# A change to a kernel

A Trainium2 kernel in Tile. Each change is traced through the code before it is run; then its result is given, and at the end why.

## The inputs

From the reference program:

~~~python
D_MODEL = 1024
BATCH = 1
SEQ = 512
DEPTH = 2
GRID_W = 64
CTX_LEN = 256
HEAD_DIM = 64
CONV_W = 512
CONV_K = 31
NA_HEADS = 8
NA_W = NA_HEADS * HEAD_DIM
NA_KH_MAX = 8
NA_KW = 16
NA_QCW = 16
NA_KCW = 32
NA_NCB = GRID_W // NA_QCW
GQA_Q_HEADS = 8
GQA_KV_HEADS = 2
GQA_Q_W = GQA_Q_HEADS * HEAD_DIM
GQA_KV_W = GQA_KV_HEADS * HEAD_DIM
Q_BLOCK = 128
N_BRANCH = 3
FFN_HIDDEN = ((8 * D_MODEL + 767) // 768) * 256
ROPE_THETA = 10000.0
EPS = 1e-6
NEG = -1e30
IN_SPLITS = (2 * CONV_W, NA_W, NA_W, NA_W, GQA_Q_W, GQA_KV_W, GQA_KV_W, N_BRANCH * D_MODEL)
IN_WIDTH = sum(IN_SPLITS)
kernel_name = "hybrid_conv_natten_gqa_diffusion_trunk"
_drawn_inputs = setup_inputs
def setup_inputs(seed: int = 0) -> dict:
    key = jax.random.key(seed)
    ks = jax.random.split(key, 23)
    L, D = DEPTH, D_MODEL
    def nrm(k, shape, s):
        return jax.random.normal(k, shape, jnp.float32) * s
    return {
        "x": nrm(ks[0], (BATCH, SEQ, D), 1.0),
        "c": nrm(ks[1], (BATCH, D), 1.0),
        "ctx": nrm(ks[2], (BATCH, CTX_LEN, D), 1.0),
        "c_ctx": nrm(ks[3], (D,), 1.0),
        "w_mod": nrm(ks[4], (L, D, 6 * D), 0.5 * D ** -0.5),
        "b_mod": nrm(ks[5], (L, 6 * D), 0.01),
        "norm1_g": 1.0 + nrm(ks[6], (L, D), 0.05),
        "norm2_g": 1.0 + nrm(ks[7], (L, D), 0.05),
        "w_in": nrm(ks[8], (L, D, IN_WIDTH), D ** -0.5),
        "conv_w": nrm(ks[9], (L, CONV_K, CONV_W), CONV_K ** -0.5),
        "conv_b": nrm(ks[10], (L, CONV_W), 0.01),
        "conv_ln_g": 1.0 + nrm(ks[11], (L, CONV_W), 0.05),
        "conv_ln_b": nrm(ks[12], (L, CONV_W), 0.01),
        "w_conv_out": nrm(ks[13], (L, CONV_W, D), CONV_W ** -0.5),
        "na_rpb": nrm(ks[14], (L, NA_HEADS, 2 * NA_KH_MAX - 1, 2 * NA_KW - 1), 0.1),
        "w_na_out": nrm(ks[15], (L, NA_W, D), NA_W ** -0.5),
        "q_norm_g": 1.0 + nrm(ks[16], (L, HEAD_DIM), 0.05),
        "k_norm_g": 1.0 + nrm(ks[17], (L, HEAD_DIM), 0.05),
        "w_gqa_out": nrm(ks[18], (L, GQA_Q_W, D), GQA_Q_W ** -0.5),
        "w_out": nrm(ks[19], (L, D, D), D ** -0.5),
        "w_ffn_in": nrm(ks[20], (L, D, 2 * FFN_HIDDEN), D ** -0.5),
        "w_ffn_out": nrm(ks[21], (L, FFN_HIDDEN, D), FFN_HIDDEN ** -0.5),
        "final_g": 1.0 + nrm(ks[22], (D,), 0.05),
    }
def setup_inputs(seed=0):
    import zlib
    import numpy as np
    out = dict(_drawn_inputs(seed))
    spreads = {}
    factors = {'b_mod': 4.298,
     'norm1_g': 6.256,
     'conv_b': 8.0,
     'conv_ln_g': 6.424,
     'conv_ln_b': 8.0,
     'na_rpb': 8.0,
     'q_norm_g': 8.0,
     'k_norm_g': 8.0}
    for name, (base, spread) in spreads.items():
        noise = np.random.default_rng([zlib.crc32(name.encode()), seed]).standard_normal(out[name].shape)
        drawn = base * np.exp(spread * noise) if base else spread * noise
        out[name] = __import__('jax').numpy.asarray(drawn.astype(out[name].dtype))
    for name, factor in factors.items():
        out[name] = (out[name] * factor).astype(out[name].dtype)
    return out
~~~

## The kernel

This version passes the check below. Parts that the changes do not touch are left out, as marked.

~~~python
from contextlib import ExitStack
import concourse.bass as bass
import concourse.tile as tile
from concourse import mybir
from concourse._compat import with_exitstack
from concourse.masks import make_identity
F32 = mybir.dt.float32
F32R = mybir.dt.float32r
AF = mybir.ActivationFunctionType
ALU = mybir.AluOpType
AX = mybir.AxisListType
PSUM = bass.MemoryType.PSUM
DRAM = bass.MemoryType.DRAM
PE = mybir.EngineType.PE
SP = mybir.EngineType.SP
P = 128
DEPTH = 2
D = 1024
KT = D // P
SEQ = 512
CTX = 256
TOK = SEQ + CTX
EPS = 1e-6
NEG = -1e30
NPRE = 3
SKEW = 3
NHID = 22
HID_CHUNKS = ((0, 8), (8, 7), (15, 7))
TAPS = 31
PAD = 15
TUNE = dict(nu=31, hid=14, ahead=0, ps=(3, 2, 2, 1), rb=2, pre=(10, 10, 15, 15), ub=6, mp=False, bgp=1.2, gp=(4, 4, 4, 4), wb=3)
V_N1, V_N2, V_CB, V_LG, V_LB, V_CW, V_BM = 0, 8, 16, 20, 24, 28, 152
V_LAYER = 200
V_FINAL = DEPTH * V_LAYER
NVEC = V_FINAL + 8
def f32(ap):
    return ap.bitcast(F32)
@with_exitstack
def trunk(es: ExitStack, tc: tile.TileContext, xin, cvec, vecs, gq, rope, wmod_s, wmod_r, w_in, w_gqa,
          rpb, w_br, w_out, w_fi, w_fo, out):
    nc = tc.nc
    act, dve, pool, pe, dma = nc.scalar, nc.vector, nc.gpsimd, nc.tensor, nc.sync
    cp = es.enter_context(tc.tile_pool(name="const", bufs=1))
    mp = es.enter_context(tc.tile_pool(name="main", bufs=1))
    dp = es.enter_context(tc.tile_pool(name="spill", bufs=1, space=DRAM))
    pp = es.enter_context(tc.tile_pool(name="psum", bufs=1, space=PSUM))
    NU = TUNE["nu"]
    def unit(name, dt=F32):
        return mp.tile([P, TOK], dt, tag="u", bufs=NU, name=name)
    def wide(name, dt=F32):
        return mp.tile([P, 816], dt, tag="U", bufs=6, name=name)
    def small(name, n):
        return mp.tile([P, n], F32, tag="sm%d" % n, bufs=8, name=name)
    PS_BUFS = dict(zip(("mm", "s", "t", "o"), TUNE["ps"]))
    def psum(tag, name):
        return pp.tile([P, 512], F32, tag=tag, bufs=PS_BUFS[tag], name=name)
    turn = [0]
    def psum_any(name):
        turn[0] += 1
        return psum(("mm", "s", "mm", "s", "s")[turn[0] % 5], name)
    ident = cp.tile([P, P], F32, name="ident")
    make_identity(nc, ident)
    ones = cp.tile([P, P], F32, name="ones")
    dve.memset(ones, 1.0)
    mhalf = cp.tile([P, 24], F32, name="mhalf")
    dve.memset(mhalf, -0.5)
    cT = cp.tile([P, KT, 2], F32, name="cT")
    dma.dma_start(cT, cvec)
    vec = cp.tile([P, NVEC], F32, name="vec")
    dma.dma_start(vec, vecs)
    cs = cp.tile([P, KT, 2], F32, name="cs")
    cth = cp.tile([P, KT, 2], F32, name="cth")
    act.activation(cth, cT, AF.Tanh, scale=0.5)
    dve.tensor_scalar(cth, cth, 0.5, 0.5, ALU.mult, ALU.add)
    dve.tensor_mul(cs, cth, cT)
    cs4 = cp.tile([P, KT, 4], F32R, name="cs4")
    dve.tensor_copy(cs4[:, :, 0:2], cs)
    dve.tensor_sub(cs4[:, :, 2:4], cs, f32(cs4[:, :, 0:2]))
    sel = cp.tile([4, 2], F32, name="sel")
    dve.tensor_add(sel, ident[0:4, 0:2], ident[0:4, 2:4])
    mods = [cp.tile([P, 48, 2], F32, name="mods%d" % l) for l in range(DEPTH)]
    scl1 = [cp.tile([P, KT, 2], F32, name="scl1_%d" % l) for l in range(DEPTH)]
    scl2 = [cp.tile([P, KT, 2], F32, name="scl2_%d" % l) for l in range(DEPTH)]
    hlb = cp.tile([P, DEPTH * 4], F32, name="hlb")
    for l in range(DEPTH):
        dve.tensor_scalar(hlb[:, l * 4:l * 4 + 4], vec[:, l * V_LAYER + V_LB:l * V_LAYER + V_LB + 4],
                          0.5, None, ALU.mult)
    xd = dp.tile([KT, P, TOK], F32, name="xd")
    gd = [dp.tile([24, P, TOK], F32, name="gd%d" % l) for l in range(DEPTH)]
    od = [dp.tile([8, P, TOK], F32, name="od%d" % l) for l in range(DEPTH)]
    def lv(l, off, n=1):
        b = l * V_LAYER + off
        return vec[:, b:b + n]
    last_lo = [None]
    start_dma = [None]
    def load_w(src, n):
        raw = mp.tile([P, 1024], F32, tag="wraw", bufs=TUNE["rb"], name="wraw")
        with tc.issue_after(start_dma[0]):
            dma.dma_start(raw[:, :n], src)
        hi = mp.tile([P, 1024], F32R, tag="whi", bufs=TUNE["wb"], name="whi")
        lo = mp.tile([P, 1024], F32R, tag="wlo", bufs=TUNE["wb"], name="wlo")
        act.copy(hi[:, :n], raw[:, :n])
        last_lo[0] = dve.tensor_sub(lo[:, :n], raw[:, :n], f32(hi[:, :n])).ins
        return hi, lo
    def load_wk(src, k):
        hi, lo = load_w(src, k * P)
        return (hi[:, :k * P].rearrange("p (k f) -> p k f", k=k),
                lo[:, :k * P].rearrange("p (k f) -> p k f", k=k))
    def group_steps(ps, wk, ah, al, c0, c1):
        n = len(ah)
        i = 0
        for k in range(n):
            for w, a in ((wk[0], ah), (wk[0], al), (wk[1], ah)):
                pe.matmul(ps[:, :c1 - c0], w[:, k, :], a[k][:, c0:c1], start=i == 0, stop=i == 3 * n - 1)
                i += 1
            yield 3 * (c1 - c0)
    def drain(steps):
        for _ in steps:
            pass
    def group(*args):
        drain(group_steps(*args))
    def mods_start(sp, blk):
        ps = psum(("mm", "s", "mm", "s")[blk], "mps")
        for kk in range(KT // 2):
            raw = sp.tile([P, 1024], F32, tag="sraw", bufs=4, name="sraw")
            start_dma[0] = dma.dma_start(raw, wmod_s[blk, kk]).ins
            hi = sp.tile([P, 1024], F32R, tag="shi", bufs=3, name="shi")
            lo = sp.tile([P, 1024], F32R, tag="slo", bufs=3, name="slo")
            act.copy(hi, raw)
            dve.tensor_sub(lo, raw, f32(hi))
            for i in range(2):
                k = kk * 2 + i
                for j, w in enumerate((hi, lo)):
                    pe.matmul(ps[0:4, :], cs4[:, k, :], w[:, i * 512:i * 512 + 512],
                              start=k + j == 0, stop=k + j == KT)
        row = sp.tile([4, 512], F32, tag="srow", bufs=2, name="srow")
        act.copy(row, ps[0:4, :])
        po = psum("t", "mpo")
        for i in range(4):
            pe.matmul(po[:, 2 * i:2 * i + 2], row[:, i * P:i * P + P], sel, start=True, stop=True)
        f0 = blk * 4
        dve.tensor_tensor(mods[0][:, f0:f0 + 4, :], po[:, 0:8].rearrange("p (i v) -> p i v", v=2),
                          lv(0, V_BM + f0, 4).unsqueeze(2).broadcast_to([P, 4, 2]), ALU.add)
    def mods_rest(rp, l, blk, nv=2, on_pool=False):
        st = {}
        def piece(k):
            raw = rp.tile([P, 512], F32, tag="mraw", bufs=2, name="mraw")
            dma.dma_start(raw, wmod_r[l, blk, k])
            if k == 0:
                st["a"] = mp.tile([P, 2, 512], F32, tag="macc", bufs=1, name="macc")
            a = st["a"]
            for v in range(nv):
                c = cs[:, k, v:v + 1]
                if on_pool:
                    if k == 0:
                        pool.tensor_scalar(a[:, v, :], raw, c, 1.0, ALU.mult, ALU.mult)
                    else:
                        t = rp.tile([P, 512], F32, tag="mtmp", bufs=1, name="mtmp")
                        pool.tensor_scalar(t, raw, c, 1.0, ALU.mult, ALU.mult)
                        pool.tensor_add(a[:, v, :], a[:, v, :], t)
                elif k == 0:
                    dve.tensor_scalar(a[:, v, :], raw, c, None, ALU.mult)
                else:
                    dve.scalar_tensor_tensor(a[:, v, :], raw, c, a[:, v, :], ALU.mult, ALU.add)
        def fin():
            ps = psum("t", "mps")
            a = st["a"]
            for i in range(4):
                for v in range(nv):
                    c = i * 2 + v
                    pe.matmul(ps[:, c:c + 1], a[:, v, i * P:(i + 1) * P], ones[:, 0:1], start=True, stop=True)
            f0 = blk * 4
            dve.tensor_tensor(mods[l][:, f0:f0 + 4, 0:nv],
                              ps[:, 0:8].rearrange("p (i v) -> p i v", v=2)[:, :, 0:nv],
                              lv(l, V_BM + f0, 4).unsqueeze(2).broadcast_to([P, 4, nv]), ALU.add)
        return [lambda k=k: piece(k) for k in range(KT)] + [None, None, fin]
    def make_scale(dst, l, goff, m0, nv=2):
        for v in range(nv):
            dve.scalar_tensor_tensor(dst[:, :, v], mods[l][:, m0:m0 + 8, v], 1.0, lv(l, goff, 8),
                                     ALU.add, ALU.mult)
    def make_scale_part(f):
        for v in range(2):
            dve.scalar_tensor_tensor(scl1[0][:, f:f + 4, v], mods[0][:, 8 + f:12 + f, v], 1.0,
                                     lv(0, V_N1 + f, 4), ALU.add, ALU.mult)
    def col_power(acc, offs, scale, name):
        n = len(offs)
        ps = psum("t", "ss")
        for j, o in enumerate(offs):
            pe.matmul(ps[:, j:j + 1], acc[:, o:o + P], ones[:, 0:1], start=True, stop=True)
        v = small(name + "v", 24)
        dve.tensor_scalar(v[:, :n], ps[:, :n], scale, EPS, ALU.mult, ALU.add)
        r = small(name + "r", 24)
        pool.tensor_tensor(r[:, :n], v[:, :n], mhalf[:, :n], ALU.pow)
        return r
    def bcast_diag(r, n):
        dg = unit("dg")
        dve.tensor_tensor(dg[:, :n * P].rearrange("p (n t) -> p n t", t=P),
                          ident.unsqueeze(1).broadcast_to([P, n, P]),
                          r[:, :n].unsqueeze(2).broadcast_to([P, n, P]), ALU.mult)
        return dg
    def bcast_mm(dg, n, tag, name):
        res = []
        for c0 in range(0, n * P, 512):
            c1 = min(c0 + 512, n * P)
            ps = psum(tag, name)
            pe.matmul(ps[:, :c1 - c0], ones, dg[:, c0:c1], start=True, stop=True)
            res.append((ps, c0, c1))
        return res
    def bcast_cols(r, n, tag, name):
        return bcast_mm(bcast_diag(r, n), n, tag, name)
    def square_acc(xt, acc, f, c0, c1):
        if f == 0:
            act.activation(acc[:, c0:c1], xt[:, c0:c1], AF.Square)
        else:
            sq = unit("sq")
            act.activation(sq[:, c0:c1], xt[:, c0:c1], AF.Square)
            dve.tensor_add(acc[:, c0:c1], acc[:, c0:c1], sq[:, c0:c1])
    def norm_mod(xts, acc, segs, l, scl, m0, H=None, r=None):
        lo_c, hi_c = segs[0][0], segs[-1][1]
        n = (hi_c - lo_c) // P
        if r is None:
            r = col_power(acc, [lo_c + j * P for j in range(n)], 1.0 / D, "n")
        bc = bcast_cols(r, n, "s", "nbc")
        if H is None:
            H = [], []
        for k in range(KT):
            t = unit("nt")
            if len(H[0]) <= k:
                H[0].append(unit("hh", F32R))
                H[1].append(unit("hl", F32R))
            h, lo = H[0][k], H[1][k]
            for c0, c1, v in segs:
                ps, b0 = [(q, lo_c + q0) for q, q0, q1 in bc if lo_c + q0 <= c0 < lo_c + q1][0]
                dve.scalar_tensor_tensor(t[:, c0:c1], xts[k][:, c0:c1], scl[:, k, v:v + 1],
                                         ps[:, c0 - b0:c1 - b0], ALU.mult, ALU.mult)
                sh = mods[l][:, m0 + k, v:v + 1]
                act.activation(h[:, c0:c1], t[:, c0:c1], AF.Identity, bias=sh)
                dve.scalar_tensor_tensor(lo[:, c0:c1], t[:, c0:c1], sh, f32(h[:, c0:c1]), ALU.add, ALU.subtract)
        return H
    def ranges(T):
        return [(c0, min(c0 + 512, T)) for c0 in range(0, T, 512)]
    def skewed(segs, T, skew=True):
        if not skew:
            return [(f, q, None) for f in range(KT) for q in segs]
        whole = segs if segs[0][2] != segs[1][2] else [(0, T, 0)]
        res = [(f, q, None) for f in range(KT - SKEW) for q in whole]
        return res + [(f, q, q if f == KT - 1 else None) for q in segs for f in range(KT - SKEW, KT)]
    BOTH = [(0, SEQ, 0), (SEQ, TOK, 1)]
    xts = []
    acc = unit("acc")
    with tc.tile_pool(name="start", bufs=1) as sp, tc.manual_schedule(engines={PE, SP}):
        for f in range(KT):
            xt = unit("x0")
            dma.dma_start(xt, xin[f])
            square_acc(xt, acc, f, 0, TOK)
            xts.append(xt)
        mods_start(sp, 0)
        start_r = col_power(acc, [j * P for j in range(TOK // P)], 1.0 / D, "n")
        mods_start(sp, 2)
        make_scale_part(0)
        mods_start(sp, 1)
        mods_start(sp, 3)
        make_scale_part(4)
    H = None
    for l in range(DEPTH):
        last = l == DEPTH - 1
        TQ = SEQ if last else TOK
        NTQ = TQ // P
        segs = [(0, 256, 0), (256, SEQ, 0)] if last else BOTH
        bg = []
        def bg_step(n):
            with tc.issue_after(last_lo[0]):
                while n > 0 and bg:
                    b = bg.pop(0)
                    if b is None:
                        return
                    b()
                    n -= 1
        def bg_all():
            while bg:
                bg_step(len(bg))
        if l == 0:
            H = norm_mod(xts, acc, BOTH, l, scl1[l], 0, r=start_r)
        hh, hl = H
        mrg = {}
        def load_branch(sl):
            yield 0
            h, lo, o = unit("aoh", F32R), unit("aol", F32R), unit("aor")
            dma.dma_start(o[:, :TQ], od[l][sl - 4, :, :TQ])
            act.copy(h[:, :TQ], o[:, :TQ])
            dve.tensor_sub(lo[:, :TQ], o[:, :TQ], f32(h[:, :TQ]))
            mrg["o", sl] = (h, lo)
        def branch(f, b):
            fp, fi = f // 2, f % 2
            if fi == 0 or ("w", fp, b) not in mrg:
                mrg["w", fp, b] = load_wk(w_br[l, b, fp], 8)
            w = mrg["w", fp, b]
            if b == 0:
                mrg["y", f] = unit("ys")
            y = mrg["y", f]
            tg = unit("tg")
            dma.dma_start(tg[:, :TQ], gd[l][b * 8 + f, :, :TQ])
            wk = (w[0][:, fi * 4:fi * 4 + 4, :], w[1][:, fi * 4:fi * 4 + 4, :])
            src = [mrg["o", b * 4 + k] for k in range(4)]
            for c0, c1 in ranges(TQ):
                ps = psum_any("br")
                yield from group_steps(ps, wk, [q[0] for q in src], [q[1] for q in src], c0, c1)
                if b == 0:
                    dve.scalar_tensor_tensor(y[:, c0:c1], tg[:, c0:c1], 1.0, ps[:, :c1 - c0], ALU.add, ALU.mult)
                else:
                    dve.scalar_tensor_tensor(tg[:, c0:c1], tg[:, c0:c1], 1.0, ps[:, :c1 - c0], ALU.add, ALU.mult)
                    pool.tensor_add(y[:, c0:c1], y[:, c0:c1], tg[:, c0:c1])
        with tc.tile_pool(name="att%d" % l, bufs=1) as ap:
            gt = ap.tile([P, 4, 64], F32, tag="gt", bufs=1, name="gt")
            dma.dma_start(gt, gq[l])
            rraw = unit("rraw")
            dma.dma_start(rraw, rope)
            rr = rraw.rearrange("p (t z d) -> p t z d", t=6, z=2)
            tabs = []
            for i, sc in ((0, 0.125), (2, 1.0)):
                tb = unit("rtab")
                tv = tb.rearrange("p (t z d) -> p t z d", t=6, z=2)
                for z in range(2):
                    g = gt[:, i + z, :].unsqueeze(1).broadcast_to([P, 6, 64])
                    dve.scalar_tensor_tensor(tv[:, :, z, :], rr[:, :, z, :], sc, g, ALU.mult, ALU.mult)
                tabs.append(tv)
            def rope_norm(raw, tok0, ntok, nh, tab):
                n = ntok * nh
                sq = unit("rsq")
                act.activation(sq[:, :n * 64], raw[:, :n * 64], AF.Square)
                ss = small("rss", 24)
                dve.tensor_reduce(ss[:, :n], sq[:, :n * 64].rearrange("p (n d) -> p n d", d=64), AX.X, ALU.add)
                dve.tensor_scalar(ss[:, :n], ss[:, :n], 1.0 / 64, EPS, ALU.mult, ALU.add)
                r = small("rr", 24)
                pool.tensor_tensor(r[:, :n], ss[:, :n], mhalf[:, :n], ALU.pow)
                rv = raw.rearrange("p (n d) -> p n d", d=64)
                dve.tensor_tensor(rv, rv, r[:, :n].unsqueeze(2).broadcast_to([P, n, 64]), ALU.mult)
                r4 = raw.rearrange("p (t h d) -> p t h d", t=ntok, h=nh)
                tb = unit("rtb")
                t4 = tb[:, :n * 64].rearrange("p (t h d) -> p t h d", t=ntok, h=nh)
# ... lines 341 to 355 left out
                if nlat:
                    w = nlat * nh * 64
                    dve.tensor_add(raw[:, :w], raw[:, :w], tb[:, :w])
            FIRST = ("mm", "s", "s", "mm", "s")
            def load_gqa(ch):
                return [load_w(w_gqa[l, ch, i], 1024) for i in range(2)]
            def gqa_steps(ps, w2, t):
                i = 0
                for k in range(KT):
                    wh, wl = w2[k // 4]
                    o = (k % 4) * 256
                    for a, w in ((hh, wh), (hh, wl), (hl, wh)):
                        pe.matmul(ps[:, :256], a[k][:, t * P:(t + 1) * P], w[:, o:o + 256],
                                  start=i == 0, stop=i == 3 * KT - 1)
                        i += 1
                    yield 3 * 256
            def split2(ps, hi, lo, c0, c1, scale=None):
                n = c1 - c0
                if scale is None:
                    act.copy(hi[:, c0:c1], ps[:, :n])
                    dve.tensor_sub(lo[:, c0:c1], ps[:, :n], f32(hi[:, c0:c1]))
                else:
                    act.activation(hi[:, c0:c1], ps[:, :n], AF.Copy, scale=scale)
                    dve.scalar_tensor_tensor(lo[:, c0:c1], ps[:, :n], scale, f32(hi[:, c0:c1]),
                                             ALU.mult, ALU.subtract)
            def stack_q(hi, lo, T):
                res = []
                for h in range(2):
                    q = unit("qs", F32R)
                    dma.dma_start(f32(q)[0:64, :T], f32(hi)[h * 64:h * 64 + 64, :T])
                    dma.dma_start(f32(q)[64:128, :T], f32(lo)[h * 64:h * 64 + 64, :T])
                    res.append(q)
                return res
            def stack_k(hi, lo):
                res = []
                for h in range(2):
                    pr = []
                    for src in (hi, lo):
                        k = unit("ks", F32R)
                        dma.dma_start(f32(k)[0:64], f32(src)[h * 64:h * 64 + 64])
                        dma.dma_start(f32(k)[64:128], f32(src)[h * 64:h * 64 + 64])
                        pr.append(k)
                    res.append(pr)
                return res
            def transpose_pair(src, T, tag):
                hi = unit("th", F32R)
                lo = unit("tl", F32R)
                for c0, c1 in ranges(T):
                    ps = psum(tag, "tp")
                    for t in range(c0 // P, c1 // P):
                        pe.transpose(ps[:, t * P - c0:t * P - c0 + P], src(t), ident)
                    split2(ps, hi, lo, c0, c1)
                return hi, lo
            w2 = load_gqa(2)
            kraw = unit("kraw")
            gv = [unit("gv", F32R).rearrange("p (t h z d) -> p t h z d", t=3, h=2, z=2) for _ in range(2)]
            for t in range(6):
                ps = psum(FIRST[t % 5], "gq")
                drain(gqa_steps(ps, w2, t))
                act.copy(kraw[:, t * P:(t + 1) * P], ps[:, 0:P])
                vps = ps[:, P:2 * P].rearrange("p (h d) -> p h d", h=2)
                act.copy(gv[t // 3][:, t % 3, :, 0, :], vps)
                dve.tensor_tensor(gv[t // 3][:, t % 3, :, 1, :], vps, f32(gv[t // 3][:, t % 3, :, 0, :]),
                                  ALU.subtract)
            rope_norm(kraw, 0, 6, 2, tabs[1])
            gk = []
            def turn_k():
                gk.extend(stack_k(*transpose_pair(lambda t: kraw[:, t * P:(t + 1) * P], TOK, "s")))
            gq_st = {}
            plan = []
            def next_w():
                while len(plan) > 0 and len(ready) < 2:
                    ready.append(plan.pop(0)())
                return ready.pop(0)
            ready = []
            def gqa_q_chunk(ch):
                steps = []
                def tok(t):
                    if t == 0:
                        gq_st["w"] = load_gqa(ch) if ch == 0 else next_w()
                        gq_st["raw"] = [unit("qraw") for _ in range(2)]
                    ps = psum(FIRST[t % 5] if ch == 0 else "mm", "gq")
                    yield from gqa_steps(ps, gq_st["w"], t)
                    act.copy(gq_st["raw"][t // 3][:, (t % 3) * 256:(t % 3) * 256 + 256], ps[:, :256])
                def fin():
                    raw = gq_st["raw"]
                    if NTQ == 4:
                        rope_norm(raw[0], 0, 3, 4, tabs[0])
                        rope_norm_q1(raw[1])
                    else:
                        for i in range(2):
                            rope_norm(raw[i], 3 * i, 3, 4, tabs[0])
                def turn_pair(pr):
                    yield 0
                    raw = gq_st["raw"]
                    hi, lo = transpose_pair(
                        lambda t: raw[t // 3][:, (t % 3) * 256 + pr * P:(t % 3) * 256 + pr * P + P], TQ,
                        "s" if ch == 0 else "mm")
                    gq_st[ch * 2 + pr] = stack_q(hi, lo, TQ)
                def rope_norm_q1(raw1):
                    rope_norm(raw1[:, 0:256], 3, 1, 4, tabs[0])
                def tok_fin(t):
                    yield from tok(t)
                    if t == NTQ - 1:
                        fin()
# ... lines 461 to 465 left out
            UW = TQ + 2 * PAD + (0 if last else PAD)
            YW = UW - 2 * PAD
            utiles, ytiles = [], []
            def utile(name):
                return wide(name)[:, :UW]
            def conv_taps(j, t):
                if t == 0:
                    ytiles.append(utile("y"))
                u, y = utiles[j], ytiles[j]
                w = lv(l, V_CW + j * TAPS + t)
                if t == 0:
                    dve.tensor_scalar(y[:, :YW], u[:, 0:YW], w, lv(l, V_CB + j), ALU.mult, ALU.add)
                else:
                    dve.scalar_tensor_tensor(y[:, :YW], u[:, t:t + YW], w, y[:, :YW], ALU.mult, ALU.add)
            def glu(j):
# ... lines 481 to 487 left out
                for c0, c1 in ranges(TQ):
                    ps = psum("mm", "ga")
                    group(ps, wk, hh, hl, c0, c1)
                    act.activation(sg[:, c0:c1], ps[:, :c1 - c0], AF.Tanh, scale=0.5)
                    dve.tensor_scalar(sg[:, c0:c1], sg[:, c0:c1], 0.5, 0.5, ALU.mult, ALU.add)
                wk = load_wk(w_in[l, j], KT)
                for c0, c1 in ranges(TQ):
                    ps = psum("mm", "va")
                    group(ps, wk, hh, hl, c0, c1)
                    if c0 == 0:
# ... lines 498 to 506 left out
            def ln_bcast(dg, name):
                bc = bcast_mm(dg, len(offs), "mm", "lbc")
                t = utile(name)
                act.copy(t[:, 0:SEQ], bc[0][0][:, 0:SEQ])
                if not last:
                    pool.memset(t[:, SEQ:SEQ + PAD], 0.0)
                    act.copy(t[:, SEQ + PAD:YW], bc[1][0][:, 0:CTX])
                return t
            def ln_mean():
                s = utile("lns")
                dve.tensor_add(s[:, :YW], ytiles[0][:, :YW], ytiles[1][:, :YW])
                dve.tensor_add(s[:, :YW], s[:, :YW], ytiles[2][:, :YW])
                dve.tensor_add(s[:, :YW], s[:, :YW], ytiles[3][:, :YW])
                ln["s"] = s
            def ln_mean2():
                s = ln["s"]
                ps = psum("t", "lnm")
                for j, o in enumerate(offs):
                    pe.matmul(ps[:, j:j + 1], s[:, o:o + P], ones[:, 0:1], start=True, stop=True)
                m = small("lnmean", 24)
                dve.tensor_scalar(m[:, :len(offs)], ps[:, :len(offs)], 1.0 / 512, None, ALU.mult)
                ln["m"] = bcast_diag(m, len(offs))
            def ln_mean3():
                ln["mean"] = ln_bcast(ln["m"], "lnmb")
            def ln_center(j):
                y = ytiles[j]
                dve.tensor_sub(y[:, :YW], y[:, :YW], ln["mean"][:, :YW])
                if j == 0:
                    ln["ss"] = utile("lnss")
                    act.activation(ln["ss"][:, :YW], y[:, :YW], AF.Square)
                else:
                    sq = unit_sq()
                    act.activation(sq[:, :YW], y[:, :YW], AF.Square)
                    dve.tensor_add(ln["ss"][:, :YW], ln["ss"][:, :YW], sq[:, :YW])
            def unit_sq():
                if "sq" not in ln:
                    ln["sq"] = ln["mean2"] = utile("lnsq")
                return ln["sq"]
            def ln_rstd():
                ln["r"] = bcast_diag(col_power(ln["ss"], offs, 1.0 / 512, "ln"), len(offs))
            def ln_rstd2():
                ln["rb"] = ln_bcast(ln["r"], "lnrb")
            def ln_out(j):
# ... lines 550 to 553 left out
                th = utile("lnth")
                act.activation(th[:, :YW], y[:, :YW], AF.Tanh, bias=hlb[:, l * 4 + j:l * 4 + j + 1], scale=0.5)
                dve.tensor_scalar(y[:, :YW], y[:, :YW], b, 0.5, ALU.add, ALU.mult)
                dve.scalar_tensor_tensor(y[:, :YW], th[:, :YW], 1.0, y[:, :YW], ALU.add, ALU.mult)
# ... lines 558 to 560 left out
                def v4(t):
                    return t[:, 0:SEQ].rearrange("p (h r c) -> p h r c", h=8, r=8)
                act.copy(v4(h), src)
                dve.tensor_tensor(v4(lo), src, v4(f32(h)), ALU.subtract)
                if not last:
                    act.copy(h[:, SEQ:TOK], y[:, SEQ + PAD:YW])
                    dve.tensor_sub(lo[:, SEQ:TOK], y[:, SEQ + PAD:YW], f32(h[:, SEQ:TOK]))
                mrg["o", j] = (h, lo)
# ... lines 569 to 573 left out
            if l == 0:
                more = []
                for blk in range(4, 10):
                    more += mods_rest(ap, 0, blk, on_pool=TUNE["mp"])
                more.append(lambda: make_scale(scl2[0], 0, V_N2, 32))
                nb, nm_ = len(bg), len(more)
# ... lines 580 to 582 left out
            def na_pair(p):
                st = {}
                def q_part(r):
                    if r[0] == 0:
                        st["w"] = next_w()
                        st["hi"], st["lo"] = unit("nqh", F32R), unit("nql", F32R)
                    ps = psum("mm", "nq")
                    yield from group_steps(ps, st["w"], hh, hl, *r)
                    split2(ps, st["hi"], st["lo"], *r, scale=0.125)
                    if r[1] == TQ:
                        na_st["q", p] = stack_q(st["hi"], st["lo"], TQ)
                def k_part(r):
                    if r[0] == 0:
                        st["w"] = next_w()
                        st["hi"], st["lo"] = unit("nkh", F32R), unit("nkl", F32R)
                    ps = psum("mm", "nk")
                    yield from group_steps(ps, st["w"], hh, hl, *r)
                    split2(ps, st["hi"], st["lo"], *r)
                    if r[1] == TOK:
                        na_st["k", p] = stack_k(st["hi"], st["lo"])
                def v_part(r):
                    if r[0] == 0:
                        st["w"] = next_w()
                        st["v"] = unit("nvf")
                    ps = psum("mm", "nv")
                    yield from group_steps(ps, st["w"], hh, hl, *r)
                    act.copy(st["v"][:, r[0]:r[1]], ps[:, :r[1] - r[0]])
                def v_turn(starts):
                    yield 0
                    vs = na_st.setdefault(("v", p), {})
                    if True:
                        vt = unit("nv", F32R).rearrange("p (t h z d) -> p t h z d", t=3, h=2, z=2)
                        tp = psum("t", "nvt")
                        for i, s0 in enumerate(starts):
                            pe.transpose(tp[:, i * P:(i + 1) * P], st["v"][:, s0:s0 + P], ident)
                        tv = tp[:, :3 * P].rearrange("p (t h d) -> p t h d", t=3, h=2)
                        act.copy(vt[:, :, :, 0, :], tv)
                        dve.tensor_tensor(vt[:, :, :, 1, :], tv, f32(vt[:, :, :, 0, :]), ALU.subtract)
                        for i, s0 in enumerate(starts):
                            vs[s0] = vt[:, i]
                vt = [lambda s=s: v_turn(s) for s in ((0, 128, 256), (384, 512, 640), (64, 192, 320))]
                def steps(part, w, T):
                    return [(r, (lambda: load_wk(w_in[l, w], KT)) if r[0] == 0 else None, part) for r in ranges(T)]
                return (steps(k_part, 12 + p, TOK) + steps(q_part, 8 + p, TQ), steps(v_part, 16 + p, TOK), vt)
            def gate(g):
                st = {}
                def part(r):
                    if r[0] == 0:
                        st["w"] = next_w()
                    ps = psum("mm", "gt")
                    yield from group_steps(ps, st["w"], hh, hl, *r)
                    t = ap.tile([P, 512], F32, tag="gtan", bufs=2, name="gtan")
                    act.activation(t[:, :r[1] - r[0]], ps[:, :r[1] - r[0]], AF.Tanh, scale=0.5)
                    dma.dma_start(gd[l][g, :, r[0]:r[1]], t[:, :r[1] - r[0]])
                def first():
                    return load_wk(w_in[l, 20 + g], KT)
                return [(r, first if r[0] == 0 else None, part) for r in ranges(TQ)]
            st_o = {}
            def unit_s(u, qi):
                K = u["k"]
                for qt in (u["qt"][qi],):
                    qc = slice(qt * P, qt * P + P)
                    pt = ap.tile([P, TOK], F32, tag="p", bufs=4, name="pt")
                    sm = small("sm", 4)
                    nm = small("nm", 4)
                    Q = u["q"]
                    def score(o, k0, k1):
                        pe.matmul(o, Q[:, qc], K[0][:, k0:k1], start=True, stop=False)
                        pe.matmul(o, Q[:, qc], K[1][:, k0:k1], start=False, stop=True)
                    if u["kind"] == "na":
                        k0 = 64 * (0, 1, 3, 4)[qt]
                        s = psum("s", "s")
                        score(s[:, 256:512], SEQ, TOK)
                        score(s[:, 0:256], k0, k0 + 256)
                        m = small("m", 4)
                        dve.tensor_reduce(m[:, 0:1], s[:, 256:512], AX.X, ALU.max)
                        b = u["bias"][:, (0, 1, 1, 2)[qt], :]
                        dve.tensor_tensor_reduce(out=s[:, 0:256], in0=s[:, 0:256], in1=b, scale=1.0,
                                                 scalar=m[:, 0:1], op0=ALU.add, op1=ALU.max,
                                                 accum_out=m[:, 1:2])
# ... lines 663 to 665 left out
                    elif u["kind"] == "gqa":
                        s1 = psum("s", "s")
                        score(s1, 0, SEQ)
                        s2 = psum("s", "s")
                        score(s2[:, :CTX], SEQ, TOK)
                        dve.tensor_reduce(nm[:, 1:2], s1, AX.X, ALU.max, negate=True)
                        dve.tensor_reduce(nm[:, 2:3], s2[:, :CTX], AX.X, ALU.max, negate=True)
                        dve.tensor_tensor(nm[:, 0:1], nm[:, 1:2], nm[:, 2:3], ALU.min)
                        act.activation(pt[:, 0:SEQ], s1, AF.Exp, bias=nm[:, 0:1], accum_out=sm[:, 1:2])
# ... lines 675 to 677 left out
                    else:
                        s = psum("s", "s")
                        score(s[:, :CTX], SEQ, TOK)
                        dve.tensor_reduce(nm[:, 0:1], s[:, :CTX], AX.X, ALU.max, negate=True)
                        act.activation(pt[:, 0:CTX], s[:, :CTX], AF.Exp, bias=nm[:, 0:1], accum_out=sm[:, 0:1])
                        w = CTX
# ... lines 684 to 687 left out
            def unit_t(u, qi):
                nk = u["w"] // P
                if qi == 0:
                    u["pT"] = [ap.tile([P, 1536], F32R, tag="pT", bufs=3, name=n)[:, :2 * nk * P].rearrange(
                        "p (q k t) -> p q k t", q=2, k=nk) for n in ("pTh", "pTl")]
                hv, lw = u["pT"]
                step = 3 if nk == 6 else nk
                if True:
                    for k0 in range(0, nk, step):
                        ps = psum("t", "pt")
                        for k in range(k0, k0 + step):
                            pe.transpose(ps[:, (k - k0) * P:(k - k0 + 1) * P], u["p"][qi][:, k * P:(k + 1) * P], ident)
                        pv = ps[:, :step * P].rearrange("p (k t) -> p k t", k=step)
                        act.copy(hv[:, qi, k0:k0 + step, :], pv)
                        dve.tensor_tensor(lw[:, qi, k0:k0 + step, :], pv, f32(hv[:, qi, k0:k0 + step, :]),
                                          ALU.subtract)
            def unit_v(u):
                hv, lw = u["pT"]
                h = u["h"]
                if u["first"]:
                    st_o["ps"] = psum("o", "o")
                ops = st_o["ps"]
                c = 256 * u["jp"]
                if u["kind"] == "na":
                    seq = [(u["v"][SEQ + (k - 2) * P][:, h], m[:, :, k, :], c, 256) for k in (2, 3) for m in (hv, lw)]
                    for qi, qt in enumerate(u["qt"]):
                        k0 = 64 * (0, 1, 3, 4)[qt]
                        seq += [(u["v"][k0 + k * P][:, h], m[:, qi, k, :], c + qi * P, P)
                                for k in (0, 1) for m in (hv, lw)]
                else:
                    nk = u["w"] // P
                    vs = u["v"]
                    seq = [(vs(k), m[:, :, k, :], c, 256) for k in range(nk) for m in (hv, lw)]
                for i, (v, m, o, n) in enumerate(seq):
                    pe.matmul(ops[:, o:o + n], v.rearrange("p z d -> p (z d)"), m, start=i == 0, stop=i == len(seq) - 1)
                if not u["end"]:
                    return
                n, c0 = u["span"], u["c0"]
                if u["new"]:
                    st_o["o"] = ap.tile([P, TOK], F32, tag="oe", bufs=2, name="oe")
# ... lines 728 to 730 left out
                tmp = ap.tile([P, 512], F32, tag="oh", bufs=1, name="oh")
                act.copy(tmp[a:a + 64, :n], ops[b:b + 64, :n])
                dve.tensor_add(o[a:a + 64, c0:c0 + n], ops[a:a + 64, :n], tmp[a:a + 64, :n])
                if u["done"]:
                    if u["slot"] == 7:
                        h, lo = unit("aoh", F32R), unit("aol", F32R)
                        act.copy(h[:, :TQ], o[:, :TQ])
                        dve.tensor_sub(lo[:, :TQ], o[:, :TQ], f32(h[:, :TQ]))
                        mrg["o", 7] = (h, lo)
                    else:
                        dma.dma_start(od[l][u["slot"] - 4, :, :TQ], o[:, :TQ])
            def head_units(kind, p, sub, get):
                res = []
                for jp in range(2):
                    res.append(dict(kind=kind, jp=jp, qt=(2 * jp, 2 * jp + 1), first=jp == 0, end=jp == 1,
                                    span=SEQ, c0=0, new=sub == 0, sub=sub, done=last and sub == 1, get=get,
                                    slot=(4 if kind == "na" else 8) + p))
                if not last:
                    res.append(dict(kind="ctx", jp=0, qt=(4, 5), first=True, end=True, span=CTX, c0=SEQ, new=False,
                                    sub=sub, done=sub == 1, get=get, slot=(4 if kind == "na" else 8) + p))
                return res
            def gqa_get(p, sub):
                def get(u):
                    kv = p // 2
                    u["q"] = gq_st[p][sub]
                    u["k"] = gk[kv]
                    k0 = 4 if u["kind"] == "ctx" else 0
                    u["v"] = lambda k: gv[(k + k0) // 3][:, (k + k0) % 3, kv]
                    u["h"] = kv
                return get
            bias_st = {}
            def na_get(p, sub):
                def get(u):
# ... lines 764 to 772 left out
                    if u["jp"] == 0:
                        bias_st["b"] = ap.tile([P, 3, 256], F32, tag="bias", bufs=2, name="bias")
# ... lines 775 to 780 left out
            def add(steps, label=None):
                for q in steps:
                    if isinstance(q, tuple):
                        r, w, part = q
                        if w is not None:
                            plan.append(w)
                        q = lambda r=r, part=part: part(r)
                    fills.append(q)
                if label is not None:
                    need[label] = len(fills)
# ... lines 791 to 846 left out
            def fill_to(n):
                while done[0] < n:
                    advance()
            def pull(cols):
                while spent[0] < cols:
                    if advance() is None:
                        return
            AHEAD = TUNE["ahead"]
            def start(i, qi):
                if i >= nu:
                    return
                u = units[i]
                if qi == 0:
                    fill_to(need[units[min(i + AHEAD, nu - 1)]["need"]])
                    u["get"](u)
                unit_s(u, qi)
# ... lines 863 to 898 left out
        with tc.tile_pool(name="mrg%d" % l, bufs=1) as gp:
# ... lines 900 to 902 left out
            for f in range(KT):
# ... lines 904 to 906 left out
                h = gp.tile([P, TOK], F32R, tag="yhl", bufs=16, name="yh")
                lo = gp.tile([P, TOK], F32R, tag="yhl", bufs=16, name="yl")
# ... lines 909 to 914 left out
            H = None
            wks = {}
            for f, (c0, c1, v), end in skewed(segs, TQ):
                if f not in wks:
                    wks[f] = load_wk(w_out[l, f], KT)
                xo = gp.tile([P, SEQ], F32, tag="xo", bufs=2, name="xo")
# ... lines 921 to 926 left out
                if end:
                    H = norm_mod(xts, acc, [end], l, scl2[l], 24, H)
        hh, hl = H
        with tc.tile_pool(name="ffn%d" % l, bufs=1) as fp_:
# ... lines 931 to 943 left out
            for ci, (k0, nk) in enumerate(HID_CHUNKS):
                lastc = ci == len(HID_CHUNKS) - 1
                gh, gl = [], []
                for i in range(k0, k0 + nk):
                    rs = [(c0, c1) for c0, c1, v in segs] if i < 3 else ranges(TQ)
                    sg = fp_.tile([P, TOK], F32, tag="sg", bufs=2, name="sg")
# ... lines 950 to 955 left out
                    h = fp_.tile([P, TOK], F32R, tag="hid", bufs=TUNE["hid"], name="hidh")
                    lo = (wide("hidl", F32R) if i % 2 else
                          fp_.tile([P, TOK], F32R, tag="hid", bufs=TUNE["hid"], name="hidl"))
# ... lines 959 to 968 left out
                if lastc:
                    acc = unit("acc")
                    bg_all()
                    H = None
                wks = {}
                for f, (c0, c1, v), end in skewed(segs if lastc else [(c0, c1, v) for v, (c0, c1) in
# ... lines 975 to 986 left out
                    if not last:
                        if v == 0:
                            dma.dma_start(xd[f, :, c0:c1], xts[f][:, c0:c1])
                        if end:
                            H = norm_mod(xts, acc, [end], 1, scl1[1], 0, H)
# ... lines 992 to 1002 left out
def layout(i):
    import numpy as np
    L = DEPTH
    a = {k: np.asarray(v) for k, v in i.items()}
    perm = np.arange(SEQ).reshape(8, 8, 8).transpose(1, 0, 2).reshape(-1)
    def c(t):
        return np.ascontiguousarray(t)
    def fm(t):
        return t.T.reshape(KT, P, -1)
# ... lines 1012 to 1014 left out
    def cols(t, n):
        return t.reshape(n, P).T
# ... lines 1017 to 1042 left out
    def ftiles(w):
        n = w.shape[2] // P
        return w.reshape(L, KT, P, n, P).transpose(0, 3, 2, 1, 4).reshape(L, n, P, KT * P)
# ... lines 1046 to 1070 left out
def kernel(**inputs):
# ... lines 1072 to 1076 left out
    args = {k: nc.dram_tensor(k, v.shape, mybir.dt.from_np(v.dtype), kind="ExternalInput").ap()
            for k, v in arrays.items()}
    args["out"] = nc.dram_tensor("out", (KT, P, SEQ), F32, kind="ExternalOutput").ap()
# ... lines 1080 to 1087 left out
~~~

## The check

Each version is built for the chip and then run in the instruction-level simulator with its race detector on. The run must end, and the outputs must be finite and agree with the reference within bounds. A version can fail by a data race, a semaphore race, a deadlock, NaN or inf, wrong values, a read of memory that it has not written, or a refusal by the build. The simulator fills memory that was never written with NaN and refuses most reads of bytes that still belong to an earlier tile. Tile gives a tile its slot at its first write; tiles of one tag take their slots in the order in which the code first writes them, while other ready work may be reordered; a deadlock over slots is found when the kernel is built.

## Change 1, to the kernel above

~~~diff
--- before.py
+++ after.py
@@ -73,11 +73,6 @@
     act.activation(cth, cT, AF.Tanh, scale=0.5)
     dve.tensor_scalar(cth, cth, 0.5, 0.5, ALU.mult, ALU.add)
     dve.tensor_mul(cs, cth, cT)
-    cs4 = cp.tile([P, KT, 4], F32R, name="cs4")
-    dve.tensor_copy(cs4[:, :, 0:2], cs)
-    dve.tensor_sub(cs4[:, :, 2:4], cs, f32(cs4[:, :, 0:2]))
-    sel = cp.tile([4, 2], F32, name="sel")
-    dve.tensor_add(sel, ident[0:4, 0:2], ident[0:4, 2:4])
     mods = [cp.tile([P, 48, 2], F32, name="mods%d" % l) for l in range(DEPTH)]
     scl1 = [cp.tile([P, KT, 2], F32, name="scl1_%d" % l) for l in range(DEPTH)]
     scl2 = [cp.tile([P, KT, 2], F32, name="scl2_%d" % l) for l in range(DEPTH)]
@@ -120,24 +115,18 @@
     def group(*args):
         drain(group_steps(*args))
     def mods_start(sp, blk):
-        ps = psum(("mm", "s", "mm", "s")[blk], "mps")
+        ps = psum("mm", "mps")
         for kk in range(KT // 2):
-            raw = sp.tile([P, 1024], F32, tag="sraw", bufs=4, name="sraw")
+            raw = sp.tile([P, 1024], F32, tag="sraw", bufs=8, name="sraw")
             start_dma[0] = dma.dma_start(raw, wmod_s[blk, kk]).ins
-            hi = sp.tile([P, 1024], F32R, tag="shi", bufs=3, name="shi")
-            lo = sp.tile([P, 1024], F32R, tag="slo", bufs=3, name="slo")
-            act.copy(hi, raw)
-            dve.tensor_sub(lo, raw, f32(hi))
             for i in range(2):
                 k = kk * 2 + i
-                for j, w in enumerate((hi, lo)):
-                    pe.matmul(ps[0:4, :], cs4[:, k, :], w[:, i * 512:i * 512 + 512],
-                              start=k + j == 0, stop=k + j == KT)
-        row = sp.tile([4, 512], F32, tag="srow", bufs=2, name="srow")
-        act.copy(row, ps[0:4, :])
+                pe.matmul(ps[0:2, :], cs[:, k, :], raw[:, i * 512:i * 512 + 512], start=k == 0, stop=k == KT - 1)
+        row = sp.tile([2, 512], F32, tag="srow", bufs=2, name="srow")
+        act.copy(row, ps[0:2, :])
         po = psum("t", "mpo")
         for i in range(4):
-            pe.matmul(po[:, 2 * i:2 * i + 2], row[:, i * P:i * P + P], sel, start=True, stop=True)
+            pe.transpose(po[:, 2 * i:2 * i + 2], row[:, i * P:i * P + P], ident[0:2, 0:2])
         f0 = blk * 4
         dve.tensor_tensor(mods[0][:, f0:f0 + 4, :], po[:, 0:8].rearrange("p (i v) -> p i v", v=2),
                           lv(0, V_BM + f0, 4).unsqueeze(2).broadcast_to([P, 4, 2]), ALU.add)
@@ -187,6 +176,8 @@
         ps = psum("t", "ss")
         for j, o in enumerate(offs):
             pe.matmul(ps[:, j:j + 1], acc[:, o:o + P], ones[:, 0:1], start=True, stop=True)
+        return power(ps, n, scale, name)
+    def power(ps, n, scale, name):
         v = small(name + "v", 24)
         dve.tensor_scalar(v[:, :n], ps[:, :n], scale, EPS, ALU.mult, ALU.add)
         r = small(name + "r", 24)
@@ -215,12 +206,12 @@
             sq = unit("sq")
             act.activation(sq[:, c0:c1], xt[:, c0:c1], AF.Square)
             dve.tensor_add(acc[:, c0:c1], acc[:, c0:c1], sq[:, c0:c1])
-    def norm_mod(xts, acc, segs, l, scl, m0, H=None, r=None):
+    def norm_mod(xts, acc, segs, l, scl, m0, H=None, bc=None):
         lo_c, hi_c = segs[0][0], segs[-1][1]
         n = (hi_c - lo_c) // P
-        if r is None:
+        if bc is None:
             r = col_power(acc, [lo_c + j * P for j in range(n)], 1.0 / D, "n")
-        bc = bcast_cols(r, n, "s", "nbc")
+            bc = bcast_cols(r, n, "s", "nbc")
         if H is None:
             H = [], []
         for k in range(KT):
@@ -247,17 +238,23 @@
         return res + [(f, q, q if f == KT - 1 else None) for q in segs for f in range(KT - SKEW, KT)]
     BOTH = [(0, SEQ, 0), (SEQ, TOK, 1)]
     xts = []
-    acc = unit("acc")
     with tc.tile_pool(name="start", bufs=1) as sp, tc.manual_schedule(engines={PE, SP}):
+        n0 = TOK // P
+        ps = psum("o", "ss")
         for f in range(KT):
             xt = unit("x0")
             dma.dma_start(xt, xin[f])
-            square_acc(xt, acc, f, 0, TOK)
+            sq = unit("sq")
+            act.activation(sq, xt, AF.Square)
+            for j in range(n0):
+                pe.matmul(ps[:, j:j + 1], sq[:, j * P:j * P + P], ones[:, 0:1],
+                          start=f + j == 0, stop=f == KT - 1 and j == n0 - 1)
             xts.append(xt)
+        r = power(ps, n0, 1.0 / D, "n")
         mods_start(sp, 0)
-        start_r = col_power(acc, [j * P for j in range(TOK // P)], 1.0 / D, "n")
         mods_start(sp, 2)
         make_scale_part(0)
+        bc0 = bcast_cols(r, n0, "s", "nbc")
         mods_start(sp, 1)
         mods_start(sp, 3)
         make_scale_part(4)
@@ -280,7 +277,7 @@
             while bg:
                 bg_step(len(bg))
         if l == 0:
-            H = norm_mod(xts, acc, BOTH, l, scl1[l], 0, r=start_r)
+            H = norm_mod(xts, None, BOTH, l, scl1[l], 0, bc=bc0)
         hh, hl = H
         mrg = {}
         def load_branch(sl):
~~~

### Trace

**Step 1: the diff, hunk by hunk.**
- Hunk 1 removes `cs4` and `sel` from the const pool.
- Hunk 2 rewrites `mods_start`. The accumulator always has tag `mm`, `sraw` has 8 buffers, and `shi`/`slo` are gone. One fp32 matmul per k goes into `ps[0:2, :]`, `row` is `[2, 512]`, and four transposes fill `po`.
- Hunk 3 splits `power` out of `col_power`.
- Hunk 4 makes `norm_mod` take `bc` in place of `r`.
- Hunk 5 drops `acc = unit("acc")`. Squares are summed on TensorE into a tile of tag `o`, and `bc0` takes tiles of tag `s` inside the start block.
- Hunk 6 calls `norm_mod(xts, None, ..., bc=bc0)`.

**Step 2: names removed.** Among the printed lines outside hunk 1, only the old `mods_start` read `cs4` and `sel`. `start_r` had one reader, which hunk 6 changes. `start_dma[0]` is still set by `dma.dma_start(raw, wmod_s[blk, kk]).ins` before any `load_w` reads it. `power` is defined after `col_power`, but both exist before either is called.

**Step 3: who binds `acc` now?** With `bc` given, `norm_mod` skips `col_power(acc, ...)`, so the `None` is never indexed. The next printed use is `norm_mod(xts, acc, [end], l, scl2[l], 24, H)` in the merge phase. The FFN phase binds its own with `acc = unit("acc")`. Whether the merge phase binds one first lies in left-out lines (900 to 902, 909 to 914 or 921 to 926), so this stays unseen and no fault can rest on it.

**Step 4: matmuls in `mods_start`.** For k=0, the stationary operand is `cs[:, 0, :]`, [128, 2] fp32, and the moving operand is `raw[:, 0:512]`, fp32. The output is `ps[0:2, :]`, 512 fp32 columns, exactly one 2 KiB bank. `start` holds at k=0 only. k=3 (kk=1, i=1) reads `raw[:, 512:1024]` and accumulates. k=7 has `stop`. Both operands are now plain fp32, so nothing mixes F32R with F32. `cs` is written by `dve.tensor_mul(cs, cth, cT)` earlier. The old four rows held the hi and lo parts of `cs` against both weight parts, and `sel` added rows v and v+2. One fp32 product gives the same sum without the split.

**Step 5: the transposes.** `row[:, i*P:i*P+P]` is [2, 128] and `ident[0:2, 0:2]` is a 2×2 identity, so the output is [128, 2] at columns 2i, 2i+1. For i=0 that is 0:2, for i=3 it is 6:8. Together they write `po[:, 0:8]`, all that the add reads. The dtype is fp32 throughout, so the half-word pairing of narrow transposes does not arise. Does a flag clear by a later transpose hurt an earlier one? The Trainium skill's PSUM page states that `first_mm` clears bits, not data, and nothing accumulates in `po`. It closes.

**Step 6: the shared-bank sum of squares.** The 48 matmuls go to `ps[:, j:j+1]`, j=0..5. Only f=0, j=0 has `start`. The output covers partitions 0:128, so its clear covers the bank in all four quadrants. At f=0, j=1, `start` is False: does it add onto never-written NaN? The PSUM page says that a matmul without `first_mm` overwrites where the bit is clear, and names this disjoint-column idiom. Column 1's bit is clear, so the write overwrites. f=0, j=5 is the same. At f=3, j=2 the bit was set at f=0, and the product adds. f=7, j=5 ends. No second `start` enters this bank, since tag `o` has its one buffer to itself until `unit_v`. Starting each column separately would also have worked only at distinct times; here the order matters, because another matmul running before f=0, j=0 would lose its bit.

**Step 7: is that order held?** The block has `manual_schedule(engines={PE, SP})`, and matmuls run in program order on TensorE. The (0, 0) matmul is first in code; its bank overlap with the others also gives an order. The read in `power` takes `ps[:, :6]` after all 48, each column having eight contributions. Each contributes the sum over 128 channels of `sq` token j*128+m, so the total over 1024 channels lands on partition m, the layout `col_power` gave.

**Step 8: SBUF slots.** `sq` and `xt` are full 768-column tiles, both written whole. Units first written are x0 and sq alternately, 16 in all, then `dg`, 17 of 31. `sq` is released by its six matmuls. In `norm_mod`, eight `x0` and 16 H tiles live together make 24, plus `nt`, leaving room. Start-pool bytes per partition were 16 + 12 + 12 + 4 = 44 KiB and are now 32 + 4 = 36 KiB.

**Step 9: `sraw` reuse.** Block 0 fills slots 0..3 and block 2 fills 4..7. Block 1 needs slots 0..3, whose readers are block 0's matmuls, earlier on TensorE. Block 3 needs block 2's. The waits that went with `shi`/`slo` are replaced by direct tracking of matmul reads of `raw`. No cycle.

**Step 10: PSUM slots held by `bc0`.** `bcast_mm` makes two tiles for 768 columns, (0, 512) and (512, 768), tag `s`, bufs 2. Both stay held until `norm_mod` reads them. If blocks 1 or 3 still asked for `s`, TensorE would stop here. They ask for `psum("mm", "mps")` and `t`; four `mm` tiles over three slots release through `act.copy(row, ...)`. The next printed `s` request comes in attention, after `norm_mod`. Total banks are 3+2+2+1 = 8, unchanged.

**Step 11: can TensorE stall at the broadcast?** It waits for `dg`, which needs `r`, which needs `power` on tag `o`. All depend on matmuls already passed. `make_scale_part(0)` needs blk 2 (columns 8:12), also passed. Blk 3 supplies 12:16 before `make_scale_part(4)`, and blks 0 and 1 supply the shifts 0:8. No circular wait.

**Step 12: `norm_mod` with `bc`.** `lo_c` is 0. Segment (0, 512) finds the first tile with b0=0. Segment (512, 768) finds the second, b0=512, columns 0:256. Each VectorE op has at most one PSUM tensor input. Other callers still compute `bc` locally. The new function-level `ps` and `r` do not disturb nested functions, which bind their own.

**Step 13: weighing.** No printed line yields a fault. The riskiest new access is the non-start matmul into columns 1..5 of the fresh bank. It is closed by `start=f + j == 0` with the bank-wide bit clear. The `s` slots held over blocks 1 and 3 are closed by `ps = psum("mm", "mps")`. The unseen merge-phase `acc` is the remaining doubt. The forecast is a pass.

Verdict before the run: it passes the check (chance of passing: 87 in 100).

### Result

The version passed the check.

## Why change 1 passed

A near version deadlocked:

~~~text
DeadlockException: Deadlock detected!
Tile mps_246 (needed by I-249, InstMatmult from kernel.py::124) is waiting for a slot of tag 's' of pool 'psum' (bufs=2); all of that tag's slots are held by nbc_242, nbc_244.
Tile gq_606 (needed by I-607, InstMatmult from kernel.py::365) is waiting for a slot of tag 'mm' of pool 'psum' (bufs=3); all of that tag's slots are held by gq_400, gq_484, gq_540.
Tile whi_600 (needed by I-602, InstTensorCopy from kernel.py::97) is waiting for a slot of tag 'whi' (without tag= or offset=, a tile's tag is its name) of pool 'main' (bufs=3); all of that tag's slots are held by whi_387, whi_393, whi_594.
[cut]
~~~

From that version to this one:

~~~diff
--- before.py
+++ after.py
@@ -116,5 +116,5 @@
         drain(group_steps(*args))
     def mods_start(sp, blk):
-        ps = psum(("mm", "s", "mm", "s")[blk], "mps")
+        ps = psum("mm", "mps")
         for kk in range(KT // 2):
             raw = sp.tile([P, 1024], F32, tag="sraw", bufs=8, name="sraw")
~~~

`bc0 = bcast_cols(r, n0, "s", "nbc")` now runs inside the start block, before `mods_start(sp, 1)` and `mods_start(sp, 3)`. For 768 columns it makes two PSUM tiles, and tag `s` has two buffers. Both stay held until `norm_mod` has read them. The line that keeps this right is `ps = psum("mm", "mps")`, because blocks 1 and 3 then ask for no `s` slot.

The near version had `psum(("mm", "s", "mm", "s")[blk], "mps")`, so block 1 asked for `s`. Its message says so: `mps_246` waits on tag `s`, held by `nbc_242` and `nbc_244`. The readers of those tiles, the `scalar_tensor_tensor` calls in `norm_mod`, also need `scl1`. For k = 4 to 7 that rests on scale columns 12 to 15 from block 3, whose matmuls stand behind block 1's on TensorE, so the slots could not be freed first. With TensorE under `manual_schedule`, the later matmuls of the start block queue behind. The `gq_606` and `whi_600` waits are likely consequences.

The deciding rule comes from the message and the code: a tile waits while every slot of its tag is held. In the passing version the four `mps` tiles pass through three `mm` slots, each freed after `act.copy(row, ps[0:2, :])`.

The sums of squares hold by `start=f + j == 0`: one clear for the bank, then overwrite on clear bits, as the Trainium skill's PSUM page states.

On a chip. No chip run of this version is shown, and a pass in the simulator leaves that open.

The trace in hindsight. The forecast was right. Step 10 decided it: it put both `nbc` tiles in the two `s` slots and closed the wait with `psum("mm", "mps")`; the near version's message confirms that wait. Step 11 gives the blocks that feed the scales and shifts, but does not say that this need is what would close the cycle. Step 13 ranks the column bits above the slots; the near run shows the slots as the fault one line away. Step 7 says that the bank overlap of the sum-of-squares matmuls also gives an order. Here Tile orders two TensorE accesses to one bank by queue order, and `manual_schedule` keeps the program order too. The conclusion of step 7 stands on that. Recounted: 48 matmuls, 17 units, 44 KiB before and 36 KiB after, four `mps` tiles over three `mm` slots, eight banks. Step 3 left the merge-phase `acc` open on left-out lines; the pass settles it, as the run met no missing or unwritten `acc`.

To carry over. When a PSUM tile's creation moves earlier in a manually ordered TensorE block, count its tag's slots and check that no later matmul in that block asks for the same tag while the held tiles' readers depend on that matmul's result or on that of a matmul behind it.
